# A change to a kernel

A Trainium2 kernel in Tile for eight cores. Each change is traced through the code before it is run; then its result is given, and at the end why.

## The inputs

From the reference program:

~~~python
D_MODEL = 1024
BATCH = 1
SEQ = 512
DEPTH = 2
HEAD_DIM = 64
BLOCK = 128
A_HEADS = 8
A_KV = 2
WINDOW = 128
B_HEADS = 8
B_KV = 2
GRID_W = 64
C_WIDTH = 512
C_GROUPS = 4
C_GROUP_DIM = C_WIDTH // C_GROUPS
CHUNK = 128
N_BRANCH = 3
BRANCH_WIDTH = 512
ROPE_THETA = 10000.0
MEM_LEN = 256
X_HEADS = 4
X_HEAD_DIM = 128
X_WIDTH = X_HEADS * X_HEAD_DIM
D_FF = 2816
CONV_W = 3
ALPHA = (2 * DEPTH) ** 0.25
BETA = (8 * DEPTH) ** -0.25
LN_EPS = 1e-5
RMS_EPS = 1e-6
A_Q_W = A_HEADS * HEAD_DIM
A_KV_W = A_KV * HEAD_DIM
B_Q_W = B_HEADS * HEAD_DIM
B_KV_W = B_KV * HEAD_DIM
IN_SIZES = (A_Q_W, A_KV_W, A_KV_W, B_Q_W, B_KV_W, B_KV_W, 2 * C_WIDTH, N_BRANCH * D_MODEL)
D_IN = sum(IN_SIZES)
kernel_name = "hybrid_gated_window_axial_gmlp_encoder"
_drawn_inputs = setup_float32
def setup_float32(seed: int = 0) -> dict:
    key = jax.random.key(0)
    ks = jax.random.split(key, 26)
    def nrm(k, shape, scale):
        return jax.random.normal(k, shape, dtype=jnp.float32) * scale
    L = DEPTH
    return {
        "x": nrm(ks[0], (BATCH, SEQ, D_MODEL), 1.0),
        "mem": nrm(ks[1], (BATCH, MEM_LEN, D_MODEL), 1.0),
        "w_in": nrm(ks[2], (L, D_MODEL, D_IN), D_MODEL ** -0.5),
        "b_gate": nrm(ks[3], (L, N_BRANCH * D_MODEL), 0.1),
        "a_sink": nrm(ks[4], (L, A_HEADS), 1.0),
        "b_q_gain": 1.0 + nrm(ks[5], (L, HEAD_DIM), 0.02),
        "b_k_gain": 1.0 + nrm(ks[6], (L, HEAD_DIM), 0.02),
        "c_ln_g": 1.0 + nrm(ks[7], (L, C_WIDTH), 0.02),
        "c_ln_b": nrm(ks[8], (L, C_WIDTH), 0.02),
        "c_ws": nrm(ks[9], (L, C_GROUPS, CHUNK, CHUNK), CHUNK ** -0.5),
        "c_bs": 1.0 + nrm(ks[10], (L, C_GROUPS, CHUNK), 0.02),
        "w_branch": nrm(ks[11], (L, N_BRANCH, BRANCH_WIDTH, D_MODEL), BRANCH_WIDTH ** -0.5),
        "w_mix_out": nrm(ks[12], (L, D_MODEL, D_MODEL), BETA * D_MODEL ** -0.5),
        "ln1_g": 1.0 + nrm(ks[13], (L, D_MODEL), 0.02),
        "ln1_b": nrm(ks[14], (L, D_MODEL), 0.02),
        "x_wq": nrm(ks[15], (L, D_MODEL, X_WIDTH), D_MODEL ** -0.5),
        "x_wkv": nrm(ks[16], (L, D_MODEL, 2 * X_WIDTH), D_MODEL ** -0.5),
        "x_wo": nrm(ks[17], (L, X_WIDTH, D_MODEL), BETA * X_WIDTH ** -0.5),
        "ln2_g": 1.0 + nrm(ks[18], (L, D_MODEL), 0.02),
        "ln2_b": nrm(ks[19], (L, D_MODEL), 0.02),
        "f_w_up": nrm(ks[20], (L, D_MODEL, 2 * D_FF), D_MODEL ** -0.5),
        "f_conv_k": nrm(ks[21], (L, CONV_W, 2 * D_FF), CONV_W ** -0.5),
        "f_conv_b": nrm(ks[22], (L, 2 * D_FF), 0.02),
        "f_w_down": nrm(ks[23], (L, D_FF, D_MODEL), BETA * D_FF ** -0.5),
        "ln3_g": 1.0 + nrm(ks[24], (L, D_MODEL), 0.02),
        "ln3_b": nrm(ks[25], (L, D_MODEL), 0.02),
    }
def setup_float32(seed=0):
    import zlib
    import numpy as np
    out = dict(_drawn_inputs(seed))
    spreads = {}
    factors = {'b_gate': 5.629,
     'a_sink': 32.198,
     'b_q_gain': 8.0,
     'b_k_gain': 8.0,
     'c_ln_g': 8.0,
     'c_ln_b': 21.757,
     'c_bs': 8.0,
     'f_conv_b': 6.126}
    for name, (base, spread) in spreads.items():
        noise = np.random.default_rng([zlib.crc32(name.encode()), seed]).standard_normal(out[name].shape)
        drawn = base * np.exp(spread * noise) if base else spread * noise
        out[name] = __import__('jax').numpy.asarray(drawn.astype(out[name].dtype))
    for name, factor in factors.items():
        out[name] = (out[name] * factor).astype(out[name].dtype)
    return out
def setup_inputs():
    return {k: jnp.asarray(v).astype(jnp.bfloat16) for k, v in setup_float32(0).items()}
~~~

## The kernel

This version passes the check below. Parts that the changes do not touch are left out, as marked.

~~~python
import math
import numpy as np
import ml_dtypes
import concourse.bass as bass
from concourse import mybir
AX = ("core_a", "core_b", "hbm")
BF = mybir.dt.bfloat16
F32 = mybir.dt.float32
ACT = mybir.ActivationFunctionType
OP = mybir.AluOpType
X = mybir.AxisListType.X
L = 2
ALPHA = (2 * L) ** 0.25
GROUPS = [list(range(8))]
def input_shard_spec():
    return {
        "x": (None, AX, None),
        "x_wkv": (None, None, AX),
        "f_w_down": (None, AX, None),
    }
def _tables():
    theta = 10000.0
    pos = np.arange(512)
    d = np.arange(64)
    inv_a = theta ** (-(d % 32) * (2.0 / 64))
    ang_a = inv_a[:, None] * pos[None, :]
    inv_b = theta ** (-(d % 16) * (2.0 / 32))
    rc = np.where(d[:, None] < 32, (pos // 64)[None, :], (pos % 64)[None, :])
    ang_b = inv_b[:, None] * rc
    t = np.stack([np.cos(ang_a), np.cos(ang_b), np.sin(ang_a), np.sin(ang_b)], 1)
    t = np.concatenate([t, t], 0)
    rope = t.reshape(128, 4, 8, 64).transpose(2, 0, 1, 3)
    mask = np.zeros((8, 64, 320))
    for r in range(8):
        q = r * 64 + np.arange(64)[:, None]
        k = (r - 2) * 64 + np.arange(320)[None, :]
        ok = (np.abs(q - k) <= 128) & (k >= 0) & (k < 512)
        mask[r] = np.where(ok, 0.0, -1e30)
    mask = np.concatenate([mask, mask], 1)
    perm_a, perm_b = np.zeros((64, 64)), np.zeros((64, 64))
    for i in range(64):
        j, s = (i + 32, -1.0) if i < 32 else (i - 32, 1.0)
        perm_a[j, i] = s
        j, s = (i + 16, -1.0) if i % 32 < 16 else (i - 16, 1.0)
        perm_b[j, i] = s
    c = np.zeros((128, 11, 128))
    cf = np.zeros((128, 5, 128))
    c[:, 0] = np.eye(128)
    for h in range(2):
        s = slice(h * 64, h * 64 + 64)
        c[s, 1, s] = perm_a
        c[s, 2, s] = 1.0 / 64
        cf[s, 0, s] = perm_b
        for e in range(2):
            t = slice(e * 64, e * 64 + 64)
            c[s, 5 + h, t] = np.eye(64)
            c[s, 7 + h, t] = perm_a
            c[s, 9 + h, t] = 1.0 / 64
            cf[s, 1 + h, t] = np.eye(64)
            cf[s, 3 + h, t] = perm_b
    c[:, 3] = 1.0 / 1024
    c[:, 4] = 1.0 / 512
    b = ml_dtypes.bfloat16
    f = np.float32
    return (np.ascontiguousarray(rope).astype(f), mask.astype(b), c.astype(b), cf.astype(f))
def kernel(tc, ins, outs):
    nc = tc.nc
    V, S, T, G = nc.vector, nc.scalar, nc.tensor, nc.gpsimd
    out = outs[0]
    rope_np, mask_np, const_np, constf_np = _tables()
    constf_d = nc.inline_tensor(constf_np, name="constf_tab")
    rope_d = nc.inline_tensor(rope_np, name="rope_tab")
    mask_d = nc.inline_tensor(mask_np, name="mask_tab")
    const_d = nc.inline_tensor(const_np, name="const_tab")
    sp = nc.sync.partition_id()
    vp = nc.vector.partition_id()
    import contextlib
    es = contextlib.ExitStack()
    with es:
        cp = es.enter_context(tc.sbuf_pool(name="cp", bufs=1))
        wp = es.enter_context(tc.sbuf_pool(name="wp", bufs=1))
        sb = es.enter_context(tc.sbuf_pool(name="sb", bufs=1))
        pp = es.enter_context(tc.psum_pool(name="pp", bufs=1))
        es.enter_context(tc.manual_schedule(engines={mybir.EngineType.Activation}))
        def acc(name="acc"):
            return pp.tile([128, 512], F32, name=name, tag="acc", bufs=4)
        def tpp(name="tp"):
            return pp.tile([128, 1024], BF, name=name, tag="tp", bufs=2)
        def smp(name="sm"):
            return pp.tile([128, 512], F32, name=name, tag="sm", bufs=2)
        def st(shape, dt, name, bufs=1, tag=None):
            return sb.tile(shape, dt, name=name, tag=tag or name, bufs=bufs)
        def aset(name):
            S.preload_act_table_set(name)
        NLE, GEL, EXP = "natural_log_exp_and_others", "gelu_and_others", "exp_and_others"
        flight = []
        DEPTH = 4
        def ld(o, i):
            ins_ = nc.sync.dma_start(out=o, in_=i)
            if len(flight) >= DEPTH:
                tc.add_manual_dep(ins_.ins, flight[-DEPTH].ins.name,
                                  mybir.DependencyInfo(mybir.DependencyClass.Sync, mybir.DependencyReason.DATA), reason="load throttle")
            flight.append(ins_)
            return ins_
        xnat = st([64, 1024], BF, "xnat", tag="xpair")
        nc.scalar.dma_start(out=xnat[:], in_=ins["x"][0])
        const = cp.tile([128, 11, 128], BF, name="const")
        nc.scalar.dma_start(out=const[:], in_=const_d[:])
        IDT, PERMA, ONES64, ONES1024 = (const[:, j] for j in range(4))
        rope = cp.tile([128, 4, 64], F32, name="rope")
        constf = cp.tile([128, 5, 128], F32, name="constf")
        mask = cp.tile([128, 320], BF, name="mask")
        eps = cp.tile([128, 3], F32, name="eps")
        V.memset(eps[:, 0:1], 1e-6)
        V.memset(eps[:, 1:2], 64e-6)
        V.memset(eps[:, 2:3], -0.5)
        W = [dict() for _ in range(L)]
        def load_in(l, parts):
            w_in = ins["w_in"][l].rearrange("(k p) c -> p k c", p=128)
            if "kv" in parts:
                w = W[l]["kv"] = wp.tile([128, 8, 2, 256], BF, name="wkvi")
                for b, c0 in enumerate((512, 1280)):
                    for k in range(0, 8, 4):
                        ld(w[:, k:k + 4, b], w_in[:, k:k + 4, c0:c0 + 256])
            for nm, c0 in (("qa", 0), ("qb", 768), ("u", 1536), ("v", 2048)):
                if nm in parts:
                    w = W[l][nm] = wp.tile([128, 8, 512], BF, name="wi" + nm)
                    for k in range(0, 8, 2):
                        ld(w[:, k:k + 2], w_in[:, k:k + 2, c0:c0 + 512])
            if "g" in parts:
                w = W[l]["g"] = wp.tile([128, 8, 3, 128], BF, name="wg")
                for n in range(3):
                    ld(w[:, :, n, :], w_in[:, :, bass.ds(sp * 128 + (2560 + n * 1024), 128)])
        def load_branch(l):
            w = wp.tile([128, 12288], BF, name="wb", tag="wbu")
            w = W[l]["wb"] = w[:].rearrange("p (n g c) -> p n g c", n=3, g=4)
            for n in (2, 0, 1):
                src = ins["w_branch"][l, n].rearrange("(g p) c -> p g c", p=128)
                for g in range(0, 4, 2):
                    ld(w[:, n, g:g + 2], src[:, g:g + 2])
        def load_mix(l):
            w = W[l]["wm"] = wp.tile([128, 8, 1024], BF, name="wm")
            src = ins["w_mix_out"][l].rearrange("(k p) c -> p k c", p=128)
            for k in range(0, 8, 2):
                ld(w[:, k:k + 2], src[:, k:k + 2])
        def load_x(l):
            w = W[l]["wq"] = wp.tile([128, 8, 512], BF, name="wq")
            src = ins["x_wq"][l].rearrange("(k p) c -> p k c", p=128)
            for k in range(0, 8, 4):
                ld(w[:, k:k + 4], src[:, k:k + 4])
            w = W[l]["wo"] = wp.tile([128, 4, 1024], BF, name="wo")
            src = ins["x_wo"][l].rearrange("(k p) c -> p k c", p=128)
            for k in range(0, 4, 2):
                ld(w[:, k:k + 2], src[:, k:k + 2])
        def load_ffn(l):
            wud = wp.tile([128, 12288], BF, name="wud", tag="wbu")
            w = W[l]["wu"] = wud[:, 0:5632].rearrange("p (k h c) -> p k h c", k=8, h=2)
            src = ins["f_w_up"][l].rearrange("(k p) (h c) -> p k h c", p=128, h=2)
            for k in range(0, 8, 4):
                for h in range(2):
                    ld(w[:, k:k + 4, h], src[:, k:k + 4, h, bass.ds(sp * 352, 352)])
            w = W[l]["wd"] = wud[:, 5632:8704].rearrange("p (k c) -> p k c", k=3)
            ld(w[:, 0:2], ins["f_w_down"][l, 0:256].rearrange("(k p) c -> p k c", p=128))
            ld(w[0:96, 2], ins["f_w_down"][l, 256:352])
        VEC = [None] * L
        LNS = ("ln1_g", "ln1_b", "ln2_g", "ln2_b", "ln3_g", "ln3_b")
        def load_vec_a(l):
            q = nc.sync
            ra = cp.tile([5, 128], BF, name=f"ra{l}")
            for j, nm in enumerate(("b_q_gain", "b_k_gain")):
                q.dma_start(out=ra[j:j + 1].rearrange("o (h d) -> o h d", h=2), in_=ins[nm][l].unsqueeze(0).unsqueeze(0).to_broadcast([1, 2, 64]))
            q.dma_start(out=ra[2:5], in_=ins["b_gate"][l].rearrange("(n c) -> n c", n=3)[:, bass.ds(sp * 128, 128)])
            VEC[l] = dict(ra=ra)
        def load_vec_b(l):
            q = nc.sync
            d = VEC[l]
            sk = cp.tile([128, 4], BF, name=f"sink{l}")
            for h in range(2):
                q.dma_start(out=sk[h * 64:h * 64 + 64].rearrange("p (a i) -> p a i", a=2),
                            in_=ins["a_sink"][l].rearrange("(a h i) -> h a i", h=2, i=2)[h].partition_broadcast(64))
            cgb = cp.tile([128, 2, 512], BF, name="cgb")
            for j, nm in enumerate(("c_ln_g", "c_ln_b")):
                q.dma_start(out=cgb[:, j], in_=ins[nm][l].partition_broadcast(128))
            bs = cp.tile([128, 4, 64], BF, name="bs")
            q.dma_start(out=bs[:], in_=ins["c_bs"][l][:, bass.ds((sp % 2) * 64, 64)].partition_broadcast(128))
            ws = cp.tile([64, 4, 128], BF, name="ws")
            q.dma_start(out=ws[:], in_=ins["c_ws"][l][:, bass.ds((sp % 2) * 64, 64), :].rearrange("g i j -> i g j"))
            rb = cp.tile([48, 128], BF, name="rb")
            for j, nm in enumerate(LNS):
                q.dma_start(out=rb[j * 8:j * 8 + 8], in_=ins[nm][l].rearrange("(m p) -> m p", p=128))
            rc = cp.tile([8, 352], BF, name="rc")
            q.dma_start(out=rc[0:6], in_=ins["f_conv_k"][l].rearrange("t (h c) -> (t h) c", h=2)[:, bass.ds(sp * 352, 352)])
            q.dma_start(out=rc[6:8], in_=ins["f_conv_b"][l].rearrange("(h c) -> h c", h=2)[:, bass.ds(sp * 352, 352)])
            d.update(sk=sk, cgb=cgb, bs=bs, ws=ws, rb=rb, rc=rc)
        def prep_vec_a(l):
            d = VEC[l]
            p = tpp()
            T.transpose(p[:, 0:5], d["ra"][:], IDT[0:5, 0:5])
            v = cp.tile([128, 5], F32, name=f"va{l}")
            V.tensor_copy(v[:], p[:, 0:5])
            pg = cp.tile([128, 5, 128], F32, name="pg")
            V.tensor_scalar(pg[:, 0], constf[:, 0], v[:, 0:1], None, op0=OP.mult)
            V.tensor_scalar(pg[:, 1:5], constf[:, 1:5], v[:, 1:2], None, op0=OP.mult)
            cg = cp.tile([128, 64], F32, name="cg")
            V.tensor_scalar(cg[:], rope[:, 1], v[:, 0:1], None, op0=OP.mult)
            hb = cp.tile([128, 3], F32, name=f"hb{l}")
            V.tensor_scalar(hb[:], v[:, 2:5], 0.5, None, op0=OP.mult)
            d.update(pg=pg, cg=cg, hb=hb)
        def prep_vec_b(l):
# ... lines 210 to 212 left out
            for ch in range(3):
                n = 128 if ch < 2 else 96
                T.transpose(p[0:n, 48 + ch * 8:56 + ch * 8], d["rc"][:, ch * 128:ch * 128 + n], IDT[0:8, 0:8])
            v = cp.tile([128, 72], F32, name="vb")
            V.tensor_copy(v[:, 0:64], p[:, 0:64])
            V.tensor_copy(v[0:96, 64:72], p[0:96, 64:72])
            d["v"] = v
            p = tpp()
            for g in range(4):
                T.transpose(p[:, g * 64:g * 64 + 64], d["ws"][:, g], IDT[0:64, 0:64])
            wsT = cp.tile([128, 4, 64], BF, name="wsT")
            V.tensor_copy(wsT[:].rearrange("p g i -> p (g i)"), p[:, 0:256])
            d["wsT"] = wsT
            for j, nm in enumerate(LNS):
                e = cp.tile([128, 8, 64], BF, name=nm)
                G.tensor_copy(e[:], v[:, j * 8:j * 8 + 8].unsqueeze(2).to_broadcast([128, 8, 64]))
                d[nm] = e
        def bc(a, n=8):
            return a.unsqueeze(1).to_broadcast([128, n, 64])
        def fl(a):
            return a.rearrange("p i t -> p (i t)")
        def bcast(o, i, kind, pat, stream=None):
            with tc.collective(replica_groups=GROUPS, shared_outs=[o], sems=1, stream=stream) as cc:
                inc = cc.remote_dma_broadcast_einops(o, i, remote_sem=cc.sems[0], **{kind: pat})
                cc.wait_inc(cc.sems[0], inc, acquire=[o])
        def layer_norm(ps, x, alpha, eps_, gt, bt):
            tq = st([128, 8, 2, 64], BF, "ln_tq", tag="xpair")
            p = smp("pst")
            for j in range(2):
                m = slice(j * 4, j * 4 + 4)
                V.scalar_tensor_tensor(tq[:, m, 0], x[:, m], alpha, ps[j][:, 0:256].rearrange("p (m t) -> p m t", t=64), op0=OP.mult, op1=OP.add)
                S.activation(tq[:, m, 1], tq[:, m, 0], ACT.Square)
                for k in range(j * 4, j * 4 + 4):
                    T.matmul(p[:, 0:128], ONES1024, tq[:, k].rearrange("p s t -> p (s t)"), start=(k == 0), stop=(k == 7))
            mean = st([128, 64], BF, "mean", 2)
            V.tensor_copy(mean[:], p[:, 0:64])
            m2 = st([128, 64], F32, "m2", 2)
            V.scalar_tensor_tensor(m2[:], p[:, 0:64], -1.0, mean[:], op0=OP.mult, op1=OP.mult)
            var = st([128, 64], F32, "var", 2)
            V.scalar_tensor_tensor(var[:], p[:, 64:128], eps_, m2[:], op0=OP.add, op1=OP.add)
            ln = st([128, 64], F32, "lnv", 2)
            S.activation(ln[:], var[:], ACT.Ln)
            rstd = st([128, 64], BF, "rstd", 2)
            S.activation(rstd[:], ln[:], ACT.Exp, scale=-0.5)
            u = st([128, 8, 64], BF, "ln_u", 1)
            V.tensor_tensor(u[:], tq[:, :, 0], bc(mean[:]), op=OP.subtract)
            y = st([128, 8, 64], BF, "x_own", 2)
            for j in range(2):
                m = slice(j * 4, j * 4 + 4)
                V.tensor_mul(u[:, m], u[:, m], bc(rstd[:], 4))
                V.tensor_mul(u[:, m], u[:, m], gt[:, m])
                V.tensor_add(y[:, m], u[:, m], bt[:, m])
            return y
        def colmm(w, rhs, n, name="ph"):
            ps = []
            for j in range(2):
                p = acc(name)
                for m in range(4):
                    for k in range(n):
                        c = (j * 4 + m) * 128
                        T.matmul(p[:, m * 64:m * 64 + 64], w[:, k, c:c + 128], rhs[:, k], start=(k == 0), stop=(k == n - 1))
                ps.append(p)
            return ps
        load_in(0, ("kv",))
        nc.scalar.dma_start(out=rope[:], in_=rope_d[bass.ds(nc.scalar.partition_id(), 1)].rearrange("o p a t -> (o p) a t"))
        nc.scalar.dma_start(out=constf[:], in_=constf_d[:])
        load_vec_a(0)
        load_in(0, ("qa", "qb", "u"))
        nc.sync.dma_start(out=mask[:], in_=mask_d[bass.ds(sp, 1)].rearrange("o p k -> (o p) k"))
        load_in(0, ("v", "g"))
        load_vec_b(0)
        load_branch(0)
        mem = st([128, 2, 1024], BF, "mem", tag="so0")
        ld(mem[:], ins["mem"][0].rearrange("(a p) c -> p a c", p=128))
        wkv = st([128, L, 8, 128], BF, "wkv", tag="so1")
        for l in range(L):
            ld(wkv[:, l], ins["x_wkv"][l].rearrange("(k p) c -> p k c", p=128))
        load_mix(0)
        load_x(0)
        load_ffn(0)
# ... lines 293 to 298 left out
        kvaA = cp.tile([128, 12, 4, 64], BF, name="kvaA")
        G.memset(kvaA[:, 0:2], 0.0)
        G.memset(kvaA[:, 10:12], 0.0)
        prep_vec_a(0)
        KVM = []
        VM = [None] * L
        def mem_kv():
            memT = st([128, 8, 256], BF, "memT", tag="ri0")
            for a in range(2):
                p = tpp()
                for k in range(8):
                    T.transpose(p[:, k * 128:k * 128 + 128], mem[:, a, k * 128:k * 128 + 128], IDT)
                V.tensor_copy(memT[:, :, a * 128:a * 128 + 128], p[:].rearrange("p (k c) -> p k c", k=8))
            kvm = cp.tile([128, L, 256], BF, name="kvm")
            for l in range(L):
                p = acc()
                for k in range(8):
                    T.matmul(p[:, 0:256], wkv[:, l, k], memT[:, k], start=(k == 0), stop=(k == 7))
                V.tensor_copy(kvm[:, l], p[:, 0:256])
            kva = cp.tile([128, 8, L, 256], BF, name="kva")
            bcast(kva[:], kvm[:], "repeat", "R p l m -> S p R l m", stream="mem")
            KVM.append(kva)
        def mem_v(l):
            vm = cp.tile([128, 2, 512], BF, name="vm")
            p = tpp()
            for h in range(4):
                for a in range(2):
                    T.transpose(p[:, (a * 4 + h) * 128:(a * 4 + h) * 128 + 128], KVM[0][:, 4 + h, l, a * 128:a * 128 + 128], IDT)
            V.tensor_copy(vm[:].rearrange("p a c -> p (a c)"), p[:])
            VM[l] = vm
        for l in range(L):
            d = VEC[l]
            w = W[l]
            xall = st([128, 8, 8, 64], BF, "xall", 1)
            bcast(xall[:], x[:], "repeat", "R p k t -> S p R k t", stream="x")
            def proj(dst, wt, c):
                for k in range(8):
                    T.matmul(dst, wt[:, k, c:c + 128], x[:, k, :], start=(k == 0), stop=(k == 7))
# ... lines 337 to 349 left out
                    T.matmul(pv[h * 64:h * 64 + 64, 0:256], x[:, k, :], w["kv"][:, k, :, 128:256], start=(k == 0), stop=(k == 7))
            pr = acc("pr")
            for j in range(4):
                T.matmul(pr[:, j * 64:j * 64 + 64], const[:, 5 + j], kraw[:], start=True, stop=True)
            ka = st([128, 4, 64], BF, "ka", 1)
            kt = st([128, 2, 64], F32, "kt", 1)
            kr = st([128, 2, 64], F32, "kr", 1)
# ... lines 357 to 364 left out
                T.matmul(prb[:, j * 64:j * 64 + 64], d["pg"][:, 1 + j], krawb[:], start=True, stop=True)
            pms = acc("pms")
            for g in range(2):
                T.matmul(pms[:, g * 64:g * 64 + 64], const[:, 9 + g], ksq[:], start=True, stop=True)
            kln = st([128, 128], F32, "kln", 1)
            S.activation(kln[:], pms[:, 0:128], ACT.Ln, bias=eps[:, 0:1])
            S.activation(kln[:], kln[:], ACT.Exp, scale=-0.5)
# ... lines 372 to 424 left out
            ug = st([128, 4, 64], BF, "ug", 1)
            S.activation(fl(ug[:]), pcu[:, 0:256], ACT.Gelu)
            xpair = st([128, 8, 2, 64], BF, "xpair", 1)
            V.tensor_copy(xpair[:].rearrange("p k r t -> p r k t"), xall[:, bass.ds((vp // 2) * 2, 2)])
            pcv = acc("pcv")
            for k in range(8):
                T.matmul(pcv[:], xpair[:, k].rearrange("p r t -> p (r t)"), w["v"][:, k], start=(k == 0), stop=(k == 7))
# ... lines 432 to 445 left out
            V.tensor_mul(vc[:], vc[:], d["cgb"][:, 0])
            V.tensor_add(vc[:], vc[:], d["cgb"][:, 1])
# ... lines 448 to 462 left out
            def sc(b, u):
# ... lines 464 to 478 left out
                P = Ps[c] = st([128, 512], BF, "P", 4)
                S.activation(P[:, 0:n], s[:, 0:n], ACT.Exp, bias=nm, accum_out=ssum[:, c:c + 1])
            def tr(b, u):
                c = b * 4 + u
                P = Ps[c]
                offs = ((0, 128, 192), (0, 128, 256, 384))[b]
                p = tpp()
                for j, o in enumerate(offs):
                    T.transpose(p[:, j * 128:j * 128 + 128], P[:, o:o + 128], IDT)
                PT = PTs[c] = st([128, 4, 128], BF, "PT", 4)
                n = len(offs)
                cpy = S.copy if (b == 0 or u % 2 == 0) else V.tensor_copy
                cpy(PT[:, 0:n].rearrange("p k q -> p (k q)"), p[:, 0:n * 128])
            def pvm(b, u):
                a = u // 2
                c = b * 4 + u
                PT = PTs[c]
                dst = po[:, c * 64:c * 64 + 64]
                if b == 0:
                    for j in range(3):
                        sl = slice(0, 128) if j < 2 else slice(64, 128)
                        T.matmul(dst, PT[sl, j], vw[sl, j, a * 64:a * 64 + 64], start=(j == 0), stop=(j == 2))
                else:
                    for j in range(4):
                        T.matmul(dst, PT[:, j], vb[:, j, a * 64:a * 64 + 64], start=(j == 0), stop=(j == 3))
# ... lines 504 to 523 left out
            def gate(n):
                p = smp("pg")
                for k in range(8):
                    T.matmul(p[:], w["g"][:, k, n], xall[:, :, k, :], start=(k == 0), stop=(k == 7))
                S.activation(sg[:, :, n, :], p[:].rearrange("p (r t) -> p r t", r=8), ACT.Tanh, bias=d["hb"][:, n:n + 1], scale=0.5)
            units = [(b, u) for b in range(2) for u in range(4)]
            gate(0)
# ... lines 531 to 541 left out
                    gate(2)
                    ga = st([128, 8, 3, 64], BF, "ga", 1)
                    bcast(ga[:], sg[:], "rearrange", "R p S n t -> S p R n t", stream="ga")
            p = acc("pmx")
            for g in range(4):
                T.matmul(p[:, g * 64:g * 64 + 64], vc[:, g * 128:g * 128 + 128], d["wsT"][:, g], start=True, stop=True)
            mx4 = st([128, 4, 64], BF, "mx4", 1)
            V.tensor_add(mx4[:], p[:, 0:256].rearrange("p (g t) -> p g t", g=4), d["bs"][:])
# ... lines 550 to 552 left out
            oT.append(oc)
            aset(NLE)
            z = []
            for n in (2, 0, 1):
                zz = st([128, 8, 64], BF, f"z{n}", 1)
                ps = colmm(w["wb"][:, n], oT[n], 4, "py")
                for j in range(2):
                    m = slice(j * 4, j * 4 + 4)
                    V.scalar_tensor_tensor(zz[:, m], ga[:, m, n, :], 1.0, ps[j][:, 0:256].rearrange("p (m t) -> p m t", t=64), op0=OP.add, op1=OP.mult)
                    if z:
                        V.tensor_add(zz[:, m], zz[:, m], z[-1][:, m])
                z.append(zz)
            ps = colmm(w["wm"], z[-1], 8)
            x = layer_norm(ps, x, 2 * ALPHA, 4e-5, d["ln1_g"], d["ln1_b"])
            if l == 0:
                mem_kv()
            mem_v(l)
            p = smp("pxq")
            for h in range(4):
                for k in range(8):
# ... lines 573 to 580 left out
            PT = st([128, 4, 128], BF, "PT", 4)
            pxo = smp("pxo")
            ss = []
            for j in range(2):
                s = acc("xs")
                for hh in range(2):
                    T.matmul(s[hh * 64:hh * 64 + 64, 0:256], xq[:, 2 * j + hh], KVM[0][:, 2 * j + hh, l, :], start=True, stop=True)
                ss.append(s)
            for j in range(2):
                s = ss[j]
# ... lines 591 to 593 left out
                P = st([128, 512], BF, "P", 4)
# ... lines 595 to 608 left out
            ps = colmm(w["wo"], xo, 4)
            x = layer_norm(ps, x, ALPHA, 1e-5, d["ln2_g"], d["ln2_b"])
            aset(GEL)
            xall = st([128, 8, 8, 64], BF, "xall", 1)
            bcast(xall[:], x[:], "repeat", "R p k t -> S p R k t", stream="x")
            if l + 1 < L:
                load_vec_a(l + 1)
                load_in(l + 1, ("kv", "qa", "qb", "u", "v", "g"))
                load_branch(l + 1)
                load_mix(l + 1)
                load_x(l + 1)
            gt = st([128, 3, 512], BF, "gt", tag="sg")
            v = d["v"]
            for ch in range(3):
                n = 128 if ch < 2 else 96
                hh = []
                for ab in range(2):
                    p = acc("pu")
                    for k in range(8):
                        T.matmul(p[0:n], w["wu"][:, k, ab, ch * 128:ch * 128 + n], xall[:, :, k, :], start=(k == 0), stop=(k == 7))
                    c0 = 48 + ch * 8
                    kc = [v[0:n, c0 + 2 * j + ab:c0 + 2 * j + ab + 1] for j in range(3)]
                    cb = v[0:n, c0 + 6 + ab:c0 + 7 + ab]
# ... lines 632 to 657 left out
                bcast(ri[:], so[:], "rearrange", "R p S m t -> S p R m t", stream=f"ff{half}")
                ris.append(ri)
            if l + 1 < L:
                load_vec_b(l + 1)
                load_ffn(l + 1)
                prep_vec_a(l + 1)
            ps = []
            for half in range(2):
                p = acc("ph")
                for r in range(8):
# ... lines 668 to 674 left out
            T.transpose(p[(m // 4) * 64:(m // 4) * 64 + 64, (m % 4) * 128:(m % 4) * 128 + 128], x[:, m], IDT)
        xo = st([128, 512], BF, "xfin", tag="z0")
        V.tensor_copy(xo[:], p[:, 0:512])
        oall = st([128, 8, 512], BF, "oall", tag="xall")
        bcast(oall[:], xo[:], "repeat", "R t c -> S t R c", stream="x")
        ov = out[0].rearrange("(r t) (h c) -> h t r c", r=8, h=2)
        nc.sync.dma_start(out=ov[0], in_=oall[0:64])
        nc.scalar.dma_start(out=ov[1], in_=oall[64:128])
~~~

## The check

Each version is built for the chip and then run in the instruction-level simulator with its race detector on. The run must end, and the outputs must be finite and agree with the reference within bounds. A version can fail by a data race, a semaphore race, a deadlock, NaN or inf, wrong values, a read of memory that it has not written, or a refusal by the build. The simulator fills memory that was never written with NaN and refuses most reads of bytes that still belong to an earlier tile. Tile gives a tile its slot at its first write; tiles of one tag take their slots in the order in which the code first writes them, while other ready work may be reordered; a deadlock over slots is found when the kernel is built. The race detector takes semaphore waits and drains, with what follows from them, as order. Queue order serves between TensorE's matmuls and transposes, except in the row-tile case below; on another engine it does not order a compute instruction's write after an earlier compute instruction's read, whatever the distance. It also counts as data races, when nothing orders them, two engines on one PSUM bank and 32-partition quadrant, reads included; two matmuls from different row tiles of one tiling mode into one bank and quadrant; and two Pool instructions in which different Q7 cores both read or both write the same 16 partitions, the cores being counted from each operand's start partition. A wait on an engine's compute instruction covers its earlier compute instructions. Most reads of SBUF or PSUM bytes last written under another tensor's name are refused, padding included.

## Change 1, to the kernel above

~~~diff
--- before.py
+++ after.py
@@ -43,32 +43,27 @@
         perm_a[j, i] = s
         j, s = (i + 16, -1.0) if i % 32 < 16 else (i - 16, 1.0)
         perm_b[j, i] = s
-    c = np.zeros((128, 11, 128))
-    cf = np.zeros((128, 5, 128))
+    c = np.zeros((128, 12, 128))
     c[:, 0] = np.eye(128)
     for h in range(2):
         s = slice(h * 64, h * 64 + 64)
         c[s, 1, s] = perm_a
         c[s, 2, s] = 1.0 / 64
-        cf[s, 0, s] = perm_b
+        c[s, 3, s] = perm_b
         for e in range(2):
             t = slice(e * 64, e * 64 + 64)
-            c[s, 5 + h, t] = np.eye(64)
-            c[s, 7 + h, t] = perm_a
-            c[s, 9 + h, t] = 1.0 / 64
-            cf[s, 1 + h, t] = np.eye(64)
-            cf[s, 3 + h, t] = perm_b
-    c[:, 3] = 1.0 / 1024
-    c[:, 4] = 1.0 / 512
+            c[s, 8 + h, t] = perm_a
+            c[s, 4 + h, t] = np.eye(64)
+            c[s, 6 + h, t] = perm_b
+            c[s, 10 + h, t] = 1.0 / 64
     b = ml_dtypes.bfloat16
     f = np.float32
-    return (np.ascontiguousarray(rope).astype(f), mask.astype(b), c.astype(b), cf.astype(f))
+    return (np.ascontiguousarray(rope).astype(f), mask.astype(b), c.astype(b))
 def kernel(tc, ins, outs):
     nc = tc.nc
     V, S, T, G = nc.vector, nc.scalar, nc.tensor, nc.gpsimd
     out = outs[0]
-    rope_np, mask_np, const_np, constf_np = _tables()
-    constf_d = nc.inline_tensor(constf_np, name="constf_tab")
+    rope_np, mask_np, const_np = _tables()
     rope_d = nc.inline_tensor(rope_np, name="rope_tab")
     mask_d = nc.inline_tensor(mask_np, name="mask_tab")
     const_d = nc.inline_tensor(const_np, name="const_tab")
@@ -94,7 +89,7 @@
             S.preload_act_table_set(name)
         NLE, GEL, EXP = "natural_log_exp_and_others", "gelu_and_others", "exp_and_others"
         flight = []
-        DEPTH = 4
+        DEPTH = 3
         def ld(o, i):
             ins_ = nc.sync.dma_start(out=o, in_=i)
             if len(flight) >= DEPTH:
@@ -104,11 +99,13 @@
             return ins_
         xnat = st([64, 1024], BF, "xnat", tag="xpair")
         nc.scalar.dma_start(out=xnat[:], in_=ins["x"][0])
-        const = cp.tile([128, 11, 128], BF, name="const")
+        const = cp.tile([128, 12, 128], BF, name="const")
         nc.scalar.dma_start(out=const[:], in_=const_d[:])
-        IDT, PERMA, ONES64, ONES1024 = (const[:, j] for j in range(4))
+        IDT, PERMA, ONES64 = (const[:, j] for j in range(3))
+        ones = cp.tile([128, 128], BF, name="ones")
+        G.memset(ones[:], 1.0 / 1024)
+        ONES1024 = ones[:]
         rope = cp.tile([128, 4, 64], F32, name="rope")
-        constf = cp.tile([128, 5, 128], F32, name="constf")
         mask = cp.tile([128, 320], BF, name="mask")
         eps = cp.tile([128, 3], F32, name="eps")
         V.memset(eps[:, 0:1], 1e-6)
@@ -129,29 +126,29 @@
                         ld(w[:, k:k + 2], w_in[:, k:k + 2, c0:c0 + 512])
             if "g" in parts:
                 w = W[l]["g"] = wp.tile([128, 8, 3, 128], BF, name="wg")
-                for n in range(3):
-                    ld(w[:, :, n, :], w_in[:, :, bass.ds(sp * 128 + (2560 + n * 1024), 128)])
+                for k in range(0, 8, 4):
+                    ld(w[:, k:k + 4].rearrange("p k n c -> p k (n c)"), w_in[:, k:k + 4, bass.ds(sp * 384 + 2560, 384)])
         def load_branch(l):
             w = wp.tile([128, 12288], BF, name="wb", tag="wbu")
             w = W[l]["wb"] = w[:].rearrange("p (n g c) -> p n g c", n=3, g=4)
             for n in (2, 0, 1):
                 src = ins["w_branch"][l, n].rearrange("(g p) c -> p g c", p=128)
-                for g in range(0, 4, 2):
-                    ld(w[:, n, g:g + 2], src[:, g:g + 2])
+                for g in range(4):
+                    ld(w[:, n, g], src[:, g])
         def load_mix(l):
             w = W[l]["wm"] = wp.tile([128, 8, 1024], BF, name="wm")
             src = ins["w_mix_out"][l].rearrange("(k p) c -> p k c", p=128)
-            for k in range(0, 8, 2):
-                ld(w[:, k:k + 2], src[:, k:k + 2])
+            for k in range(8):
+                ld(w[:, k], src[:, k])
         def load_x(l):
             w = W[l]["wq"] = wp.tile([128, 8, 512], BF, name="wq")
             src = ins["x_wq"][l].rearrange("(k p) c -> p k c", p=128)
-            for k in range(0, 8, 4):
-                ld(w[:, k:k + 4], src[:, k:k + 4])
+            for k in range(0, 8, 2):
+                ld(w[:, k:k + 2], src[:, k:k + 2])
             w = W[l]["wo"] = wp.tile([128, 4, 1024], BF, name="wo")
             src = ins["x_wo"][l].rearrange("(k p) c -> p k c", p=128)
-            for k in range(0, 4, 2):
-                ld(w[:, k:k + 2], src[:, k:k + 2])
+            for k in range(4):
+                ld(w[:, k], src[:, k])
         def load_ffn(l):
             wud = wp.tile([128, 12288], BF, name="wud", tag="wbu")
             w = W[l]["wu"] = wud[:, 0:5632].rearrange("p (k h c) -> p k h c", k=8, h=2)
@@ -160,7 +157,8 @@
                 for h in range(2):
                     ld(w[:, k:k + 4, h], src[:, k:k + 4, h, bass.ds(sp * 352, 352)])
             w = W[l]["wd"] = wud[:, 5632:8704].rearrange("p (k c) -> p k c", k=3)
-            ld(w[:, 0:2], ins["f_w_down"][l, 0:256].rearrange("(k p) c -> p k c", p=128))
+            for k in range(2):
+                ld(w[:, k], ins["f_w_down"][l, k * 128:k * 128 + 128])
             ld(w[0:96, 2], ins["f_w_down"][l, 256:352])
         VEC = [None] * L
         LNS = ("ln1_g", "ln1_b", "ln2_g", "ln2_b", "ln3_g", "ln3_b")
@@ -169,7 +167,7 @@
             ra = cp.tile([5, 128], BF, name=f"ra{l}")
             for j, nm in enumerate(("b_q_gain", "b_k_gain")):
                 q.dma_start(out=ra[j:j + 1].rearrange("o (h d) -> o h d", h=2), in_=ins[nm][l].unsqueeze(0).unsqueeze(0).to_broadcast([1, 2, 64]))
-            q.dma_start(out=ra[2:5], in_=ins["b_gate"][l].rearrange("(n c) -> n c", n=3)[:, bass.ds(sp * 128, 128)])
+            q.dma_start(out=ra[2:5], in_=ins["b_gate"][l].rearrange("(n c) -> n c", c=128)[bass.ds(sp * 3, 3)])
             VEC[l] = dict(ra=ra)
         def load_vec_b(l):
             q = nc.sync
@@ -178,17 +176,17 @@
             for h in range(2):
                 q.dma_start(out=sk[h * 64:h * 64 + 64].rearrange("p (a i) -> p a i", a=2),
                             in_=ins["a_sink"][l].rearrange("(a h i) -> h a i", h=2, i=2)[h].partition_broadcast(64))
-            cgb = cp.tile([128, 2, 512], BF, name="cgb")
+            cgb = cp.tile([128, 2, 512], BF, name="cgb", bufs=2)
             for j, nm in enumerate(("c_ln_g", "c_ln_b")):
                 q.dma_start(out=cgb[:, j], in_=ins[nm][l].partition_broadcast(128))
-            bs = cp.tile([128, 4, 64], BF, name="bs")
+            bs = cp.tile([128, 4, 64], BF, name="bs", bufs=2)
             q.dma_start(out=bs[:], in_=ins["c_bs"][l][:, bass.ds((sp % 2) * 64, 64)].partition_broadcast(128))
-            ws = cp.tile([64, 4, 128], BF, name="ws")
+            ws = cp.tile([64, 4, 128], BF, name="ws", bufs=2)
             q.dma_start(out=ws[:], in_=ins["c_ws"][l][:, bass.ds((sp % 2) * 64, 64), :].rearrange("g i j -> i g j"))
-            rb = cp.tile([48, 128], BF, name="rb")
+            rb = cp.tile([48, 128], BF, name="rb", bufs=2)
             for j, nm in enumerate(LNS):
                 q.dma_start(out=rb[j * 8:j * 8 + 8], in_=ins[nm][l].rearrange("(m p) -> m p", p=128))
-            rc = cp.tile([8, 352], BF, name="rc")
+            rc = cp.tile([8, 352], BF, name="rc", bufs=2)
             q.dma_start(out=rc[0:6], in_=ins["f_conv_k"][l].rearrange("t (h c) -> (t h) c", h=2)[:, bass.ds(sp * 352, 352)])
             q.dma_start(out=rc[6:8], in_=ins["f_conv_b"][l].rearrange("(h c) -> h c", h=2)[:, bass.ds(sp * 352, 352)])
             d.update(sk=sk, cgb=cgb, bs=bs, ws=ws, rb=rb, rc=rc)
@@ -199,8 +197,8 @@
             v = cp.tile([128, 5], F32, name=f"va{l}")
             V.tensor_copy(v[:], p[:, 0:5])
             pg = cp.tile([128, 5, 128], F32, name="pg")
-            V.tensor_scalar(pg[:, 0], constf[:, 0], v[:, 0:1], None, op0=OP.mult)
-            V.tensor_scalar(pg[:, 1:5], constf[:, 1:5], v[:, 1:2], None, op0=OP.mult)
+            V.tensor_scalar(pg[:, 1:5], const[:, 4:8], v[:, 1:2], None, op0=OP.mult)
+            V.tensor_scalar(pg[:, 0], const[:, 3], v[:, 0:1], None, op0=OP.mult)
             cg = cp.tile([128, 64], F32, name="cg")
             V.tensor_scalar(cg[:], rope[:, 1], v[:, 0:1], None, op0=OP.mult)
             hb = cp.tile([128, 3], F32, name=f"hb{l}")
@@ -213,20 +211,18 @@
             for ch in range(3):
                 n = 128 if ch < 2 else 96
                 T.transpose(p[0:n, 48 + ch * 8:56 + ch * 8], d["rc"][:, ch * 128:ch * 128 + n], IDT[0:8, 0:8])
-            v = cp.tile([128, 72], F32, name="vb")
+            v = cp.tile([128, 72], F32, name="vcols", bufs=2)
             V.tensor_copy(v[:, 0:64], p[:, 0:64])
             V.tensor_copy(v[0:96, 64:72], p[0:96, 64:72])
             d["v"] = v
             p = tpp()
             for g in range(4):
                 T.transpose(p[:, g * 64:g * 64 + 64], d["ws"][:, g], IDT[0:64, 0:64])
-            wsT = cp.tile([128, 4, 64], BF, name="wsT")
+            wsT = cp.tile([128, 4, 64], BF, name="wsT", bufs=2)
             V.tensor_copy(wsT[:].rearrange("p g i -> p (g i)"), p[:, 0:256])
             d["wsT"] = wsT
             for j, nm in enumerate(LNS):
-                e = cp.tile([128, 8, 64], BF, name=nm)
-                G.tensor_copy(e[:], v[:, j * 8:j * 8 + 8].unsqueeze(2).to_broadcast([128, 8, 64]))
-                d[nm] = e
+                d[nm] = v[:, j * 8:j * 8 + 8]
         def bc(a, n=8):
             return a.unsqueeze(1).to_broadcast([128, n, 64])
         def fl(a):
@@ -249,19 +245,23 @@
             m2 = st([128, 64], F32, "m2", 2)
             V.scalar_tensor_tensor(m2[:], p[:, 0:64], -1.0, mean[:], op0=OP.mult, op1=OP.mult)
             var = st([128, 64], F32, "var", 2)
-            V.scalar_tensor_tensor(var[:], p[:, 64:128], eps_, m2[:], op0=OP.add, op1=OP.add)
+            vi = V.scalar_tensor_tensor(var[:], p[:, 64:128], eps_, m2[:], op0=OP.add, op1=OP.add)
             ln = st([128, 64], F32, "lnv", 2)
             S.activation(ln[:], var[:], ACT.Ln)
             rstd = st([128, 64], BF, "rstd", 2)
             S.activation(rstd[:], ln[:], ACT.Exp, scale=-0.5)
             u = st([128, 8, 64], BF, "ln_u", 1)
-            V.tensor_tensor(u[:], tq[:, :, 0], bc(mean[:]), op=OP.subtract)
+            sub = V.tensor_tensor(u[:], tq[:, :, 0], bc(mean[:]), op=OP.subtract)
+            tc.add_manual_dep(sub.ins, vi.ins.name, mybir.DependencyInfo(mybir.DependencyClass.NoSync, mybir.DependencyReason.DATA), reason="variance first")
             y = st([128, 8, 64], BF, "x_own", 2)
             for j in range(2):
                 m = slice(j * 4, j * 4 + 4)
                 V.tensor_mul(u[:, m], u[:, m], bc(rstd[:], 4))
-                V.tensor_mul(u[:, m], u[:, m], gt[:, m])
-                V.tensor_add(y[:, m], u[:, m], bt[:, m])
+                for k in range(j * 4, j * 4 + 4):
+                    if k % 4 == 3:
+                        S.activation(y[:, k], u[:, k], ACT.Identity, bias=bt[:, k:k + 1], scale=gt[:, k:k + 1])
+                    else:
+                        V.tensor_scalar(y[:, k], u[:, k], gt[:, k:k + 1], bt[:, k:k + 1], op0=OP.mult, op1=OP.add)
             return y
         def colmm(w, rhs, n, name="ph"):
             ps = []
@@ -275,7 +275,6 @@
             return ps
         load_in(0, ("kv",))
         nc.scalar.dma_start(out=rope[:], in_=rope_d[bass.ds(nc.scalar.partition_id(), 1)].rearrange("o p a t -> (o p) a t"))
-        nc.scalar.dma_start(out=constf[:], in_=constf_d[:])
         load_vec_a(0)
         load_in(0, ("qa", "qb", "u"))
         nc.sync.dma_start(out=mask[:], in_=mask_d[bass.ds(sp, 1)].rearrange("o p k -> (o p) k"))
@@ -283,10 +282,11 @@
         load_vec_b(0)
         load_branch(0)
         mem = st([128, 2, 1024], BF, "mem", tag="so0")
-        ld(mem[:], ins["mem"][0].rearrange("(a p) c -> p a c", p=128))
+        for a in range(2):
+            ld(mem[:, a], ins["mem"][0, a * 128:a * 128 + 128])
         wkv = st([128, L, 8, 128], BF, "wkv", tag="so1")
         for l in range(L):
-            ld(wkv[:, l], ins["x_wkv"][l].rearrange("(k p) c -> p k c", p=128))
+            ld(wkv[:, l], ins["x_wkv"][l].rearrange("(p k) c -> p k c", k=8))
         load_mix(0)
         load_x(0)
         load_ffn(0)
@@ -300,14 +300,14 @@
         G.memset(kvaA[:, 0:2], 0.0)
         G.memset(kvaA[:, 10:12], 0.0)
         prep_vec_a(0)
-        KVM = []
+        KVM = [None] * L
         VM = [None] * L
         def mem_kv():
             memT = st([128, 8, 256], BF, "memT", tag="ri0")
             for a in range(2):
                 p = tpp()
                 for k in range(8):
-                    T.transpose(p[:, k * 128:k * 128 + 128], mem[:, a, k * 128:k * 128 + 128], IDT)
+                    T.transpose(p[:, k * 128:k * 128 + 128], mem[:, a, k:1024:8], IDT)
                 V.tensor_copy(memT[:, :, a * 128:a * 128 + 128], p[:].rearrange("p (k c) -> p k c", k=8))
             kvm = cp.tile([128, L, 256], BF, name="kvm")
             for l in range(L):
@@ -315,22 +315,27 @@
                 for k in range(8):
                     T.matmul(p[:, 0:256], wkv[:, l, k], memT[:, k], start=(k == 0), stop=(k == 7))
                 V.tensor_copy(kvm[:, l], p[:, 0:256])
-            kva = cp.tile([128, 8, L, 256], BF, name="kva")
-            bcast(kva[:], kvm[:], "repeat", "R p l m -> S p R l m", stream="mem")
-            KVM.append(kva)
+            return kvm
+        def mem_gather(l, kvm):
+            kva = cp.tile([128, 8, 256], BF, name=f"kva{l}")
+            bcast(kva[:], kvm[:, l], "repeat", "R p m -> S p R m", stream="mem")
+            KVM[l] = kva
         def mem_v(l):
-            vm = cp.tile([128, 2, 512], BF, name="vm")
+            vm = cp.tile([128, 2, 512], BF, name="vm", bufs=2)
             p = tpp()
             for h in range(4):
                 for a in range(2):
-                    T.transpose(p[:, (a * 4 + h) * 128:(a * 4 + h) * 128 + 128], KVM[0][:, 4 + h, l, a * 128:a * 128 + 128], IDT)
+                    T.transpose(p[:, (a * 4 + h) * 128:(a * 4 + h) * 128 + 128], KVM[l][:, 4 + h, a * 128:a * 128 + 128], IDT)
             V.tensor_copy(vm[:].rearrange("p a c -> p (a c)"), p[:])
             VM[l] = vm
         for l in range(L):
             d = VEC[l]
             w = W[l]
-            xall = st([128, 8, 8, 64], BF, "xall", 1)
-            bcast(xall[:], x[:], "repeat", "R p k t -> S p R k t", stream="x")
+            xall = []
+            for j in range(2):
+                t = st([128, 8, 4, 64], BF, f"xall{j}", 1)
+                bcast(t[:], x[:, j * 4:j * 4 + 4], "repeat", "R p k t -> S p R k t", stream=f"x{j}")
+                xall.append(t)
             def proj(dst, wt, c):
                 for k in range(8):
                     T.matmul(dst, wt[:, k, c:c + 128], x[:, k, :], start=(k == 0), stop=(k == 7))
@@ -350,7 +355,7 @@
                     T.matmul(pv[h * 64:h * 64 + 64, 0:256], x[:, k, :], w["kv"][:, k, :, 128:256], start=(k == 0), stop=(k == 7))
             pr = acc("pr")
             for j in range(4):
-                T.matmul(pr[:, j * 64:j * 64 + 64], const[:, 5 + j], kraw[:], start=True, stop=True)
+                T.matmul(pr[:, j * 64:j * 64 + 64], const[:, (4, 5, 8, 9)[j]], kraw[:], start=True, stop=True)
             ka = st([128, 4, 64], BF, "ka", 1)
             kt = st([128, 2, 64], F32, "kt", 1)
             kr = st([128, 2, 64], F32, "kr", 1)
@@ -365,7 +370,7 @@
                 T.matmul(prb[:, j * 64:j * 64 + 64], d["pg"][:, 1 + j], krawb[:], start=True, stop=True)
             pms = acc("pms")
             for g in range(2):
-                T.matmul(pms[:, g * 64:g * 64 + 64], const[:, 9 + g], ksq[:], start=True, stop=True)
+                T.matmul(pms[:, g * 64:g * 64 + 64], const[:, 10 + g], ksq[:], start=True, stop=True)
             kln = st([128, 128], F32, "kln", 1)
             S.activation(kln[:], pms[:, 0:128], ACT.Ln, bias=eps[:, 0:1])
             S.activation(kln[:], kln[:], ACT.Exp, scale=-0.5)
@@ -425,7 +430,8 @@
             ug = st([128, 4, 64], BF, "ug", 1)
             S.activation(fl(ug[:]), pcu[:, 0:256], ACT.Gelu)
             xpair = st([128, 8, 2, 64], BF, "xpair", 1)
-            V.tensor_copy(xpair[:].rearrange("p k r t -> p r k t"), xall[:, bass.ds((vp // 2) * 2, 2)])
+            for j in range(2):
+                V.tensor_copy(xpair[:, j * 4:j * 4 + 4].rearrange("p k r t -> p r k t"), xall[j][:, bass.ds((vp // 2) * 2, 2)])
             pcv = acc("pcv")
             for k in range(8):
                 T.matmul(pcv[:], xpair[:, k].rearrange("p r t -> p (r t)"), w["v"][:, k], start=(k == 0), stop=(k == 7))
@@ -524,7 +530,7 @@
             def gate(n):
                 p = smp("pg")
                 for k in range(8):
-                    T.matmul(p[:], w["g"][:, k, n], xall[:, :, k, :], start=(k == 0), stop=(k == 7))
+                    T.matmul(p[:], w["g"][:, k, n], xall[k // 4][:, :, k % 4, :], start=(k == 0), stop=(k == 7))
                 S.activation(sg[:, :, n, :], p[:].rearrange("p (r t) -> p r t", r=8), ACT.Tanh, bias=d["hb"][:, n:n + 1], scale=0.5)
             units = [(b, u) for b in range(2) for u in range(4)]
             gate(0)
@@ -542,6 +548,10 @@
                     gate(2)
                     ga = st([128, 8, 3, 64], BF, "ga", 1)
                     bcast(ga[:], sg[:], "rearrange", "R p S n t -> S p R n t", stream="ga")
+            if l == 0:
+                kvm = mem_kv()
+                mem_gather(0, kvm)
+                mem_v(0)
             p = acc("pmx")
             for g in range(4):
                 T.matmul(p[:, g * 64:g * 64 + 64], vc[:, g * 128:g * 128 + 128], d["wsT"][:, g], start=True, stop=True)
@@ -553,20 +563,18 @@
             oT.append(oc)
             aset(NLE)
             z = []
+            gaf = ga[:].rearrange("p r n t -> p (r n) t")
             for n in (2, 0, 1):
                 zz = st([128, 8, 64], BF, f"z{n}", 1)
                 ps = colmm(w["wb"][:, n], oT[n], 4, "py")
                 for j in range(2):
                     m = slice(j * 4, j * 4 + 4)
-                    V.scalar_tensor_tensor(zz[:, m], ga[:, m, n, :], 1.0, ps[j][:, 0:256].rearrange("p (m t) -> p m t", t=64), op0=OP.add, op1=OP.mult)
+                    V.scalar_tensor_tensor(zz[:, m], gaf[:, n * 8 + j * 4:n * 8 + j * 4 + 4], 1.0, ps[j][:, 0:256].rearrange("p (m t) -> p m t", t=64), op0=OP.add, op1=OP.mult)
                     if z:
                         V.tensor_add(zz[:, m], zz[:, m], z[-1][:, m])
                 z.append(zz)
             ps = colmm(w["wm"], z[-1], 8)
             x = layer_norm(ps, x, 2 * ALPHA, 4e-5, d["ln1_g"], d["ln1_b"])
-            if l == 0:
-                mem_kv()
-            mem_v(l)
             p = smp("pxq")
             for h in range(4):
                 for k in range(8):
@@ -584,7 +592,7 @@
             for j in range(2):
                 s = acc("xs")
                 for hh in range(2):
-                    T.matmul(s[hh * 64:hh * 64 + 64, 0:256], xq[:, 2 * j + hh], KVM[0][:, 2 * j + hh, l, :], start=True, stop=True)
+                    T.matmul(s[hh * 64:hh * 64 + 64, 0:256], xq[:, 2 * j + hh], KVM[l][:, 2 * j + hh, :], start=True, stop=True)
                 ss.append(s)
             for j in range(2):
                 s = ss[j]
@@ -609,14 +617,18 @@
             ps = colmm(w["wo"], xo, 4)
             x = layer_norm(ps, x, ALPHA, 1e-5, d["ln2_g"], d["ln2_b"])
             aset(GEL)
-            xall = st([128, 8, 8, 64], BF, "xall", 1)
-            bcast(xall[:], x[:], "repeat", "R p k t -> S p R k t", stream="x")
+            xall = []
+            for j in range(2):
+                t = st([128, 8, 4, 64], BF, f"xall{j}", 1)
+                bcast(t[:], x[:, j * 4:j * 4 + 4], "repeat", "R p k t -> S p R k t", stream=f"x{j}")
+                xall.append(t)
             if l + 1 < L:
                 load_vec_a(l + 1)
                 load_in(l + 1, ("kv", "qa", "qb", "u", "v", "g"))
-                load_branch(l + 1)
+                load_vec_b(l + 1)
                 load_mix(l + 1)
                 load_x(l + 1)
+                load_branch(l + 1)
             gt = st([128, 3, 512], BF, "gt", tag="sg")
             v = d["v"]
             for ch in range(3):
@@ -625,7 +637,7 @@
                 for ab in range(2):
                     p = acc("pu")
                     for k in range(8):
-                        T.matmul(p[0:n], w["wu"][:, k, ab, ch * 128:ch * 128 + n], xall[:, :, k, :], start=(k == 0), stop=(k == 7))
+                        T.matmul(p[0:n], w["wu"][:, k, ab, ch * 128:ch * 128 + n], xall[k // 4][:, :, k % 4, :], start=(k == 0), stop=(k == 7))
                     c0 = 48 + ch * 8
                     kc = [v[0:n, c0 + 2 * j + ab:c0 + 2 * j + ab + 1] for j in range(3)]
                     cb = v[0:n, c0 + 6 + ab:c0 + 7 + ab]
@@ -658,9 +670,10 @@
                 bcast(ri[:], so[:], "rearrange", "R p S m t -> S p R m t", stream=f"ff{half}")
                 ris.append(ri)
             if l + 1 < L:
-                load_vec_b(l + 1)
                 load_ffn(l + 1)
                 prep_vec_a(l + 1)
+                mem_gather(l + 1, kvm)
+                mem_v(l + 1)
             ps = []
             for half in range(2):
                 p = acc("ph")
@@ -675,8 +688,8 @@
             T.transpose(p[(m // 4) * 64:(m // 4) * 64 + 64, (m % 4) * 128:(m % 4) * 128 + 128], x[:, m], IDT)
         xo = st([128, 512], BF, "xfin", tag="z0")
         V.tensor_copy(xo[:], p[:, 0:512])
-        oall = st([128, 8, 512], BF, "oall", tag="xall")
-        bcast(oall[:], xo[:], "repeat", "R t c -> S t R c", stream="x")
+        oall = st([128, 8, 512], BF, "oall", tag="oall")
+        bcast(oall[:], xo[:], "repeat", "R t c -> S t R c", stream="x0")
         ov = out[0].rearrange("(r t) (h c) -> h t r c", r=8, h=2)
         nc.sync.dma_start(out=ov[0], in_=oall[0:64])
         nc.scalar.dma_start(out=ov[1], in_=oall[64:128])
~~~

### Trace

1. The diff in its own order.
- `_tables`: `constf` is folded into `const`, which grows from 11 to 12 slots. The 1/1024 and 1/512 slots go.
- `DEPTH` 4 to 3.
- New tile `ones`, written by `G.memset`.
- Gate weights: 384 adjacent columns per core, in two loads. `b_gate`: rows `sp * 3` to `sp * 3 + 2`.
- Loads of branch, mix, x, `wd` and `mem` are split finer. `wkv` uses `(p k)`, and the `mem` transposes read `k:1024:8`.
- `cgb`, `bs`, `ws`, `rb`, `rc`, `wsT`, `vm` get `bufs=2`, as does `vb`, renamed `vcols`.
- LN gains become columns of `v`. `layer_norm` gets a manual dep, and two Identity activations per call on ScalarE.
- `kva` becomes `kva0` and `kva1`. `mem_kv` moves before `pmx`, and layer 1's gather goes to the end of layer 0's FFN.
- `xall` is a list of two tiles on streams `x0` and `x1`. `oall` gets its own tag.
- `load_vec_b(l + 1)` moves earlier and `load_branch(l + 1)` later. `gaf` flattens `ga`.

2. Constant slots. Does every reader find its old matrix? The writes give 0 eye, 1 perm_a, 2 1/64, 3 perm_b, 4-5 eye placements, 6-7 perm_b, 8-9 perm_a, 10-11 1/64. `pr` read 5,6,7,8 (eye, eye, perm_a, perm_a) and now reads `(4, 5, 8, 9)`: the same. `pms` reads 10+g. `pg[:, 1:5]` takes `const[:, 4:8]`, that is eye, eye, perm_b, perm_b, the old `cf` 1 to 4. `pg[:, 0]` takes slot 3. The values 0 and ±1 are exact in bf16, and VectorE takes bf16 input with an fp32 `[P,1]` scalar. Slot 4's 1/512 has no printed reader; some readers of `const` may be left out.

3. `ones`. 1/1024 is exact in bf16. GpSimd writes SBUF, the tile has one writer, and the read at `T.matmul(p[:, 0:128], ONES1024, ...)` is a tracked dependency. The next Pool memsets start at the same partition, so the Q7 cores keep the same partitions. Closed.

4. Gate layout. Core r holds flat chunks 3r to 3r+2 of 128 columns; chunk q belongs to branch q // 8, tile q % 8. Core 0 has chunks 0,1,2; core 2 has 6,7,8, crossing into branch 1; core 7 has 21,22,23. The end is 2560 + 2688 + 384 = 5632 = `D_IN`. The bias rows `sp * 3 + n` are the same chunks, landing in `ra[2:5]` and so in `hb[:, n]`. After `R p S n t -> S p R n t`, `ga[:, r, n]` is chunk 3r+n, and `(r n)` flattens to that index. Branch n, half j needs n*8 + j*4 onward, 4 chunks. For n=2, j=1 this is 20 to 23. `gaf[:, n * 8 + j * 4:n * 8 + j * 4 + 4]` is that range.

5. Memory projection. `wkv[p, l, k]` is row 8p+k. The transpose of `mem[:, a, k:1024:8]` yields 128 columns k, k+8, ..., k+1016, so `memT[p, k]` is feature 8p+k. Both sides permute alike. The step of 8 elements is within the tensor row.

6. Finer loads. `w[:, n, g]` is `[128, 1024]` and matches `src[:, g]`; 3*4*1024 = 12288 fills `wb`. `wd` k=0,1 take rows 0-127 and 128-255, then 256-351 as before. `mem[:, a]` takes rows a*128 onward.

7. Can the throttle and the `wbu` slot close a cycle? The order of first writes is wb0, wud0, wb1, wud1 on one slot. wud0 waits for layer 0's branch matmuls; every load those need is issued earlier. wb1 waits for FFN 0 to finish with `wu` and `wd`. Before wb1 stand the `l + 1` loads into slots already released by layer 0. After it stands `load_ffn(1)`, which FFN 0 does not need. Depending on the third earlier load instead of the fourth adds only backward edges. No cycle.

8. Early `load_vec_b(1)`. Would it overwrite layer 0's vectors? FFN 0 still reads `v = d["v"]` from `VEC[0]`. `load_vec_b` writes only `cgb`, `bs`, `ws`, `rb`, `rc`, in second slots, and `sink1`, in its own slot; `vcols` is also doubled. `d.update` needs `VEC[1]`, set by `load_vec_a(l + 1)` just before. The rest of `prep_vec_b` and its call sites are left out.

9. `layer_norm`. `gt` is `v[:, j * 8:j * 8 + 8]`, column k for block k, as the broadcast copy held. Columns 0 to 47 come from `V.tensor_copy(v[:, 0:64], p[:, 0:64])`, all 128 partitions. `V.tensor_scalar` has two fp32 pointer scalars, the shared dtype needed. Identity computes scale*in + bias, and the Trainium skill lists identity among the cheap functions present in every table set. k=3 and k=7 go to ScalarE, the other six to VectorE, so all of `y` is written. The dep makes `sub` follow `vi`; `vi` needs only `p` and `m2`, never `u`. No loop. ScalarE's k=3 waits for VectorE's `tensor_mul` of half 0, which waits for `rstd`, earlier on ScalarE.

10. Split `xall`. Each tile is `[128, 8, 4, 64]`, fed by `x[:, 0:4]` and `x[:, 4:8]`. Gate and FFN matmuls use `xall[k // 4][:, :, k % 4, :]`: k=0 gives (0,0), 4 gives (1,0), 7 gives (1,3). The `xpair` copy has both sides `[128, 2, 4, 64]`, and its halves fill k 0-3 and 4-7. `acquire=[o]` names each output. No printed reader uses the old whole tensor.

11. `mem_kv` moved. Its `tp` and `acc` tiles are each evacuated by VectorE in the next statement, so they pass through the slots without being held. `mem` (`so0`), `wkv` (`so1`) and `memT` (`ri0`) are finished before FFN tiles could take those tags. `mem_v(0)` waits for a gather whose sends read only `kvm`, computed earlier on each core. Is `kvm` alive for `mem_gather(1, kvm)`? It is a one-slot `cp` tile written once, and never allocated again. `kva1` and `vm`'s second slot have no earlier owner. Indexing `KVM[l][:, 4 + h, ...]` drops only the layer dimension.

12. `oall` on `x0`. Its own slot means no earlier tile's bytes lie there; the wait on the broadcast covers the two output DMAs. How streams map to queues is unseen; `x0` was last used by layer 1's FFN gather, already awaited.

13. Space. Growth: 8192 `oall`, 2048 `cgb`, 2048 `vm`, 1024 `ws`, 704 `rc`, 512 `bs`, 512 `wsT`, 288 `vcols`, 256 each for `rb`, `ones`, `const` = 16096 bytes. Removed: 2560 `constf` and 6144 of gains. Net about 7.2 KiB. The `wp` pool is 104448 bytes unchanged, and the printed tiles of `cp` and `sb` stay far below the rest of about 208 KiB. The whole total cannot be formed.

14. Weighing. No printed line yields a fault. The riskiest new access is the gate regrouping, closed by `gaf[:, n * 8 + j * 4:n * 8 + j * 4 + 4]` matching chunk 3r+n. Next is the strided `mem` read, closed by `(p k)` on `wkv`. The remaining doubt is in the left-out lines, in a possible reader of 1/512, and in the extra stream. The forecast is a pass.

Verdict before the run: it passes the check (chance of passing: 80 in 100).

### Result

The version was refused by the build.

~~~text
ValueError: Not enough space for pool "sb" with 74 kb per partition, max_allocated=0 in MemoryType.SB. There was 68.0625 kb per partition left
Pool allocated at kernel.py:86
~~~

## Trying a fix

The message gives pool `sb` 74 KiB per partition against 68.0625 left after `cp` and `wp`: 5.9375 too many. Step 13 counted growth but never set it against the room. Halving `xall` leaves its tags at 4096 + 4096 bytes, the old 8192. The line that sets the fault off is `oall = st([128, 8, 512], BF, "oall", tag="oall")`: 8 * 512 * 2 = 8192 new bytes, where `oall` formerly shared `xall`. The printed changes to `cp` shrink it by 800 bytes, and `wp` stays at 104448. A repair must free at least 5.9375 KiB. Tag `xall0` would grow to 8192 and free only 4 KiB. The `wiqa` slot in `wp` is exactly 8192 bytes, and its layer 1 weights are finished before the output, so `oall` fits there whole.

~~~diff
--- before.py
+++ after.py
@@ -689,5 +689,5 @@
         xo = st([128, 512], BF, "xfin", tag="z0")
         V.tensor_copy(xo[:], p[:, 0:512])
-        oall = st([128, 8, 512], BF, "oall", tag="oall")
+        oall = wp.tile([128, 8, 512], BF, name="oall", tag="wiqa")
         bcast(oall[:], xo[:], "repeat", "R t c -> S t R c", stream="x0")
         ov = out[0].rearrange("(r t) (h c) -> h t r c", r=8, h=2)
~~~

`sb` falls from 74 to 66 KiB, under 68.0625, and `wp` does not grow, since both users of `wiqa` take 8192 bytes. The broadcast writes all of `oall` before the two output DMAs read it. The new risks are that remote writes land where query weights stood, which the collective has to hold back until those readers end, and that the refusal hid a second fault. `ri0` already passes from `memT` to a broadcast output, so a pass is likelier. Chance of passing: 77 in 100.

The patched version passed the check.

The run confirms that `oall` fits in `wiqa`'s slot and that no later fault was hidden; it was not run on a chip. The patch cures the fault and gives up only `oall`'s own slot. "never set it against the room" is false: step 13 compared without a sum ("far below the rest of about 208 KiB"). That the query weights are finished by then rests on left-out readers, and the second user of `ri0` named in the try is also in left-out lines. `wiqb` has the same size.

## Why change 1 failed

The deciding rule comes from the message: a pool's tags must fit together in what the pools before it leave. A tag costs its largest tile times its `bufs` for as long as its pool is open, here the whole kernel, however briefly the tile is used. Before the change, `oall` and `xall` were both 8192 bytes under one tag, so the final gather cost `sb` nothing.

On a chip. The build refuses this version, so no program exists and nothing reaches a chip.

The trace in hindsight. The forecast was wrong at step 13. It named the 8192 bytes of `oall` and then netted them against removals, giving "about 7.2 KiB". It then wrote that the printed tiles of `cp` and `sb` "stay far below the rest of about 208 KiB", though no total was formed. It was not so: the printed tiles of `cp` come to about 38 KiB and those of `sb` to about 55, before the lines left out. With `wp` at 104448 bytes, 102 KiB, about 106 KiB remain for `cp` and `sb`, so the printed tiles alone take about 93 of them. The message puts `sb` at 74 KiB, so about 19 KiB of it lies in left-out lines: the overflow could not be proved from the print, but the claim of ample room had no ground. Step 14's "No printed line yields a fault" falls with it.

The net growth was rightly counted: 16096 - 8704 = 7392 bytes. But it mixed two pools: `cp` shrank by 800 bytes net, and all of the net growth lay in `sb`. The printed warning sign was `tag="xall"` replaced by `tag="oall"`, in a kernel that aliases heavily by tag (`so0`, `ri0`, `z0`, `sg`, `xpair`). Step 12 treated the separate slot only as a gain in safety and never asked its price.

The other steps' index checks meet no contradiction in the result, and the patched version keeps that code.

To carry over. When a change adds slots or enlarges one, as when a large tile gets its own tag in place of a shared one, charge the added bytes to the pool and treat the fit as open unless the pools are summed against the usable space; net growth of about 7 KiB is not small in a kernel that already shares tags to save space.
